# State-space output weights regrouped through an ACT copy, feed-forward down products spread over all PSUM banks, and related reordering of ACT, SP and DVE work

A Trainium2 kernel in raw Bass, reviewed for correctness before it was run.

## The reference

~~~python
import math
import jax, jax.numpy as jnp
from jax import lax
import numpy as np
D_MODEL = 1024
BATCH = 1
SEQ = 1024
DEPTH = 2
SSM_WIDTH = D_MODEL // 2
SSM_GROUP = 16
SSM_GROUPS = SSM_WIDTH // SSM_GROUP
SSM_STATE = 64
DT_MIN = 1e-3
DT_MAX = 1e-1
N_HEADS = 8
QK_NOPE = 64
QK_ROPE = 32
QK_DIM = QK_NOPE + QK_ROPE
V_DIM = 64
Q_LORA = 256
KV_LORA = 128
ROPE_BASE = 10000.0
Q_BLOCK = 128
D_FF = -(-8 * D_MODEL // (3 * 256)) * 256
N_MOD = 6
EPS = 1e-6
IN_SIZES = (SSM_WIDTH, Q_LORA, KV_LORA, QK_ROPE, D_MODEL, D_MODEL)
IN_COLS = SSM_WIDTH + Q_LORA + KV_LORA + QK_ROPE + 2 * D_MODEL
kernel_name = "hybrid_s5_mla_adaln_trunk"
def rms_norm(x, g):
    xf = x.astype(jnp.float32)
    y = xf * lax.rsqrt(jnp.mean(xf * xf, axis=-1, keepdims=True) + EPS)
    return (y * g.astype(jnp.float32)).astype(x.dtype)
def rope(x, cos, sin):
    x1, x2 = jnp.split(x, 2, axis=-1)
    return jnp.concatenate([x1 * cos - x2 * sin, x2 * cos + x1 * sin], axis=-1)
def _ssm_combine(left, right):
    a1r, a1i, b1r, b1i = left
    a2r, a2i, b2r, b2i = right
    return (a2r * a1r - a2i * a1i,
            a2r * a1i + a2i * a1r,
            a2r * b1r - a2i * b1i + b2r,
            a2r * b1i + a2i * b1r + b2i)
def s5_mixer(u, a_re, a_im, log_dt, b_re, b_im, c_re, c_im, d_skip, w_glu, b_glu):
    f32 = jnp.float32
    bsz, L, _ = u.shape
    dt = jnp.exp(log_dt.astype(f32))[:, None]
    ar = a_re.astype(f32)
    ai = a_im.astype(f32)
    mag = jnp.exp(ar * dt)
    abar_re = mag * jnp.cos(ai * dt)
    abar_im = mag * jnp.sin(ai * dt)
    den = ar * ar + ai * ai
    nr = abar_re - 1.0
    ni = abar_im
    coef_re = ((nr * ar + ni * ai) / den)[..., None]
    coef_im = ((ni * ar - nr * ai) / den)[..., None]
    br = b_re.astype(f32)
    bi = b_im.astype(f32)
    bbar_re = coef_re * br - coef_im * bi
    bbar_im = coef_re * bi + coef_im * br
    ug = u.reshape(bsz, L, SSM_GROUPS, SSM_GROUP).astype(f32)
    bu_re = jnp.einsum('blgm,gpm->blgp', ug, bbar_re)
    bu_im = jnp.einsum('blgm,gpm->blgp', ug, bbar_im)
    a_seq_re = jnp.broadcast_to(abar_re[None, None], (1, L, SSM_GROUPS, SSM_STATE))
    a_seq_im = jnp.broadcast_to(abar_im[None, None], (1, L, SSM_GROUPS, SSM_STATE))
    _, _, h_re, h_im = lax.associative_scan(
        _ssm_combine, (a_seq_re, a_seq_im, bu_re, bu_im), axis=1)
    y = (jnp.einsum('blgp,gmp->blgm', h_re, c_re.astype(f32))
         - jnp.einsum('blgp,gmp->blgm', h_im, c_im.astype(f32))
         + d_skip.astype(f32).reshape(SSM_GROUPS, SSM_GROUP) * ug)
    y = jax.nn.gelu(y.reshape(bsz, L, SSM_WIDTH)).astype(u.dtype)
    return y * jax.nn.sigmoid(y @ w_glu + b_glu)
def mla_mixer(cq_in, ckv_in, kr_in, positions, cos, sin, q_norm_g, w_uq, kv_norm_g, w_uk, w_uv):
    bsz, L, _ = cq_in.shape
    cq = rms_norm(cq_in, q_norm_g)
    q = (cq @ w_uq).reshape(bsz, L, N_HEADS, QK_DIM)
    q = jnp.concatenate([q[..., :QK_NOPE],
                         rope(q[..., QK_NOPE:], cos[:, :, None], sin[:, :, None])], axis=-1)
    ckv = rms_norm(ckv_in, kv_norm_g)
    k_nope = (ckv @ w_uk).reshape(bsz, L, N_HEADS, QK_NOPE)
    v = (ckv @ w_uv).reshape(bsz, L, N_HEADS, V_DIM)
    k_pe = rope(kr_in[:, :, None, :], cos[:, :, None], sin[:, :, None])
    k = jnp.concatenate([k_nope, jnp.broadcast_to(k_pe, (bsz, L, N_HEADS, QK_ROPE))], axis=-1)
    scale = QK_DIM ** -0.5
    nb = L // Q_BLOCK
    qb = q.reshape(bsz, nb, Q_BLOCK, N_HEADS, QK_DIM).transpose(1, 0, 2, 3, 4)
    pb = positions.reshape(bsz, nb, Q_BLOCK).transpose(1, 0, 2)
    neg = jnp.finfo(jnp.float32).min
    def attend_block(args):
        qi, pi = args
        s = jnp.einsum('bqhd,bkhd->bhqk', qi, k).astype(jnp.float32) * scale
        mask = positions[:, None, None, :] <= pi[:, None, :, None]
        p = jax.nn.softmax(jnp.where(mask, s, neg), axis=-1).astype(v.dtype)
        return jnp.einsum('bhqk,bkhd->bqhd', p, v)
    o = lax.map(attend_block, (qb, pb))
    return o.transpose(1, 0, 2, 3, 4).reshape(bsz, L, N_HEADS * V_DIM)
def setup_inputs(seed: int = 0) -> dict:
    key = jax.random.key(seed)
    ks = jax.random.split(key, 32)
    nrm = jax.random.normal
    Lr = DEPTH
    G, P, M = SSM_GROUPS, SSM_STATE, SSM_GROUP
    x = nrm(ks[0], (BATCH, SEQ, D_MODEL), jnp.float32)
    c = nrm(ks[1], (BATCH, D_MODEL), jnp.float32)
    offset = jax.random.randint(ks[2], (BATCH, 1), 0, 4096, dtype=jnp.int32)
    positions = offset + jnp.arange(SEQ, dtype=jnp.int32)[None, :]
    n_idx = jnp.arange(P, dtype=jnp.float32)
    inv2 = 0.5 ** 0.5
    return {
        "x": x,
        "c": c,
        "positions": positions,
        "w_ada": nrm(ks[3], (Lr, D_MODEL, N_MOD * D_MODEL)) * (0.5 * D_MODEL ** -0.5),
        "b_ada": nrm(ks[4], (Lr, N_MOD * D_MODEL)) * 0.01,
        "norm1_g": 1.0 + 0.01 * nrm(ks[5], (Lr, D_MODEL)),
        "w_in": nrm(ks[6], (Lr, D_MODEL, IN_COLS)) * D_MODEL ** -0.5,
        "ssm_a_re": -0.5 * jnp.exp(0.02 * nrm(ks[7], (Lr, G, P))),
        "ssm_a_im": math.pi * n_idx[None, None, :] + 0.01 * nrm(ks[8], (Lr, G, P)),
        "ssm_log_dt": jax.random.uniform(ks[9], (Lr, G), jnp.float32, math.log(DT_MIN), math.log(DT_MAX)),
        "ssm_b_re": nrm(ks[10], (Lr, G, P, M)) * (inv2 * M ** -0.5),
        "ssm_b_im": nrm(ks[11], (Lr, G, P, M)) * (inv2 * M ** -0.5),
        "ssm_c_re": nrm(ks[12], (Lr, G, M, P)) * (inv2 * P ** -0.5),
        "ssm_c_im": nrm(ks[13], (Lr, G, M, P)) * (inv2 * P ** -0.5),
        "ssm_d": nrm(ks[14], (Lr, SSM_WIDTH)),
        "w_glu": nrm(ks[15], (Lr, SSM_WIDTH, SSM_WIDTH)) * SSM_WIDTH ** -0.5,
        "b_glu": nrm(ks[16], (Lr, SSM_WIDTH)) * 0.01,
        "w_a_out": nrm(ks[17], (Lr, SSM_WIDTH, D_MODEL)) * SSM_WIDTH ** -0.5,
        "q_norm_g": 1.0 + 0.01 * nrm(ks[18], (Lr, Q_LORA)),
        "w_uq": nrm(ks[19], (Lr, Q_LORA, N_HEADS * QK_DIM)) * Q_LORA ** -0.5,
        "kv_norm_g": 1.0 + 0.01 * nrm(ks[20], (Lr, KV_LORA)),
        "w_uk": nrm(ks[21], (Lr, KV_LORA, N_HEADS * QK_NOPE)) * KV_LORA ** -0.5,
        "w_uv": nrm(ks[22], (Lr, KV_LORA, N_HEADS * V_DIM)) * KV_LORA ** -0.5,
        "w_b_out": nrm(ks[23], (Lr, N_HEADS * V_DIM, D_MODEL)) * (N_HEADS * V_DIM) ** -0.5,
        "w_out": nrm(ks[24], (Lr, D_MODEL, D_MODEL)) * D_MODEL ** -0.5,
        "norm2_g": 1.0 + 0.01 * nrm(ks[25], (Lr, D_MODEL)),
        "w_gate": nrm(ks[26], (Lr, D_MODEL, D_FF)) * D_MODEL ** -0.5,
        "w_up": nrm(ks[27], (Lr, D_MODEL, D_FF)) * D_MODEL ** -0.5,
        "w_down": nrm(ks[28], (Lr, D_FF, D_MODEL)) * D_FF ** -0.5,
        "final_g": 1.0 + 0.01 * nrm(ks[29], (D_MODEL,)),
    }
def reference(x, c, positions, w_ada, b_ada, norm1_g, w_in, ssm_a_re, ssm_a_im, ssm_log_dt,
              ssm_b_re, ssm_b_im, ssm_c_re, ssm_c_im, ssm_d, w_glu, b_glu, w_a_out,
              q_norm_g, w_uq, kv_norm_g, w_uk, w_uv, w_b_out, w_out, norm2_g,
              w_gate, w_up, w_down, final_g):
    inv_freq = ROPE_BASE ** (-jnp.arange(0, QK_ROPE, 2, dtype=jnp.float32) / QK_ROPE)
    ang = positions.astype(jnp.float32)[..., None] * inv_freq
    cos = jnp.cos(ang).astype(x.dtype)
    sin = jnp.sin(ang).astype(x.dtype)
    split_pts = [int(s) for s in np.cumsum(IN_SIZES)[:-1]]
    c_act = jax.nn.silu(c)
    for l in range(DEPTH):
        mod = (c_act @ w_ada[l] + b_ada[l])[:, None, :]
        sh1, sc1, g1, sh2, sc2, g2 = jnp.split(mod, N_MOD, axis=-1)
        h = rms_norm(x, norm1_g[l]) * (1.0 + sc1) + sh1
        z = h @ w_in[l]
        u, cq_in, ckv_in, kr_in, gate_a, gate_b = jnp.split(z, split_pts, axis=-1)
        y_a = s5_mixer(u, ssm_a_re[l], ssm_a_im[l], ssm_log_dt[l], ssm_b_re[l], ssm_b_im[l],
                       ssm_c_re[l], ssm_c_im[l], ssm_d[l], w_glu[l], b_glu[l]) @ w_a_out[l]
        y_b = mla_mixer(cq_in, ckv_in, kr_in, positions, cos, sin, q_norm_g[l], w_uq[l],
                        kv_norm_g[l], w_uk[l], w_uv[l]) @ w_b_out[l]
        merged = jax.nn.sigmoid(gate_a) * y_a + jax.nn.sigmoid(gate_b) * y_b
        x = x + g1 * (merged @ w_out[l])
        h = rms_norm(x, norm2_g[l]) * (1.0 + sc2) + sh2
        x = x + g2 * ((jax.nn.silu(h @ w_gate[l]) * (h @ w_up[l])) @ w_down[l])
    return rms_norm(x, final_g)
_drawn_inputs = setup_inputs
def setup_inputs(seed=0):
    import zlib
    import numpy as np
    out = dict(_drawn_inputs(seed))
    spreads = {}
    factors = {'b_ada': 4.471,
     'norm1_g': 8.0,
     'ssm_a_re': 64.0,
     'ssm_a_im': 64.0,
     'ssm_log_dt': 64.0,
     'ssm_b_re': 64.0,
     'ssm_b_im': 64.0,
     'ssm_c_re': 64.0,
     'ssm_c_im': 64.0,
     'b_glu': 34.476,
     'q_norm_g': 8.0,
     'kv_norm_g': 8.0,
     'norm2_g': 8.0,
     'final_g': 33.738}
    for name, (base, spread) in spreads.items():
        noise = np.random.default_rng([zlib.crc32(name.encode()), seed]).standard_normal(out[name].shape)
        drawn = base * np.exp(spread * noise) if base else spread * noise
        out[name] = __import__('jax').numpy.asarray(drawn.astype(out[name].dtype))
    for name, factor in factors.items():
        out[name] = (out[name] * factor).astype(out[name].dtype)
    return out
~~~

## The kernel before

This version passed the check below.

Parts that the change does not touch are left out, as marked.

~~~python
from contextlib import ExitStack
import math
import numpy as np
import concourse.bass as bass
from concourse import mybir
from concourse.alu_op_type import AluOpType as ALU
ACT = mybir.ActivationFunctionType
F32 = mybir.dt.float32
F32R = mybir.dt.float32r
BF16 = mybir.dt.bfloat16
I32 = mybir.dt.int32
P = 128
EPS = 1e-6
QK_NOPE, QK_ROPE, V_DIM = 64, 32, 64
QK_DIM = QK_NOPE + QK_ROPE
MASK_UNIT = 2.0 ** 93
TWO_PI_PARTS = (6.28125, 0.0019350051879882812, 3.0199159819567e-07)
ROUND = 12582912.0
MAX_ANGLE = 3.1415925
ROPE_ROWS = 6
CONSTS = 5
SSM_GROUP, SSM_STATE = 16, 64
DVE_CONSTS = 6
# ... lines 24 to 55 left out
def state_space_rows(a_re, a_im, log_dt, b_re, b_im, c_re, c_im, d):
# ... lines 57 to 62 left out
    d_rows = np.tile(d.reshape(depth, groups, SSM_GROUP).transpose(0, 2, 1), (1, P // SSM_GROUP, 1))
# ... lines 64 to 67 left out
def trunk(nc, x, c, positions, pos_q, row_consts, state_space, rope_const, w_ada, w_in, w_glu, w_a_out, w_uq, w_uk, w_uv,
          w_b_out, w_out, w_gate, w_up, w_down, out):
    DEPTH, _, D = w_ada.shape
    SEQ = x.shape[1]
    KT = D // P
    TT = SEQ // P
    HALF = SEQ // 2
    SSM = w_glu.shape[1]
    G, N_STATE, M = SSM // SSM_GROUP, SSM_STATE, SSM_GROUP
    CH = 8
    NC = SEQ // CH
    Q_LORA, KV_LORA = w_uq.shape[1], w_uk.shape[1]
    HEADS = w_uk.shape[2] // QK_NOPE
    PAIRS = HEADS // 2
    FT = w_gate.shape[2] // P
    CHUNKS = FT // 2
    SPLIT = (0, SSM, SSM + Q_LORA, SSM + Q_LORA + KV_LORA, SSM + Q_LORA + KV_LORA + QK_ROPE)
    assert (D, SEQ, SSM, G, N_STATE, M, Q_LORA, KV_LORA, HEADS) == (1024, 1024, 512, 32, 64, 16, 256, 128, 8)
    assert CH * M == P and FT % 2 == 0 and CHUNKS % 2 == 1
    U_U = 0
    U_GATE = 4
    U_CKV, U_CQ, U_KR = 20, 21, 23
    LATENTS = ((2,), (0, 1))
    LATENT_ORDER = (2, 0, 1)
    Y_ORDER = (0, 2, 1, 3)
    LATENT_BANK = (0, 2, 4, 6)
    U_HEAD = 24
    U_GLU = 32
    U_MERGE = 34
    U_OUT = 42
    U_FFN = 50
    UNITS = U_FFN + 3 * FT
    assert UNITS % 2 == 0
    xs_dram = nc.dram_tensor("xs_scratch", (P, KT, SEQ), F32, kind="Internal").ap()
    gate_dram = nc.dram_tensor("gate_scratch", (2 * KT, P, SEQ), F32, kind="Internal").ap()
    u_dram = nc.dram_tensor("u_scratch", (G, M, CH, NC), F32, kind="Internal").ap()
    y_dram = nc.dram_tensor("y_scratch", (G, M, CH, NC), F32, kind="Internal").ap()
    mask_dram = nc.dram_tensor("mask_scratch", (P, TT, SEQ), BF16, kind="Internal").ap()
    rope_dram = nc.dram_tensor("rope_scratch", (2, P, SEQ), F32, kind="Internal").ap()
    c_dram = nc.dram_tensor("c_scratch", (1, D), F32, kind="Internal").ap()
    inv_dram = nc.dram_tensor("inv_scratch", (HEADS, SEQ), F32, kind="Internal").ap()
    ctx = ExitStack()
    with ctx:
# ... lines 111 to 147 left out
        K = 1024
# ... lines 149 to 175 left out
        LAT_SQ = (1, 0, 0)
# ... lines 177 to 220 left out
        where[0] = tables_at
        m_1 = sb("m_1", [P, 2, 4, CH, M])
        be = sb("be", [P, 2, 4, CH, M])
        m_tmp = sb("m_tmp", [P, 2, 4, CH, M])
        rot_b = sb("rot_b", [P, 2, 4, NC])
        h_st = sb("h_st", [P, 4, NC])
        h_sw = sb("h_sw", [P, 4, NC])
        d_col = sb("d_col", [P, G, M])
        assert where[0] <= tables_at + 24 * K
        place(8)
        yt = sb("yt", [P, 4, SEQ])
        y_lo_a = sb("y_lo_a", [P, 2, SEQ], F32R)
        place(32)
        y_hi = sb("y_hi", [P, 4, SEQ], F32R)
        glu_s = sb("glu_s", [P, 2, SEQ])
# ... lines 236 to 273 left out
        ps = ctx.enter_context(nc.psum_tensor("ps", [P, 8, 512], F32))
        def pair(b, lo=0, hi=P):
            return ps[lo:hi, b:b + 2, :].rearrange("p a b -> p (a b)")
        credits = []
        def count(name, per_layer, before=0, credit=0):
            counter = Count(ctx.enter_context(nc.semaphore(name)), per_layer, before + credit)
# ... lines 280 to 282 left out
        SLOT = 32 * (UNITS // 2)
# ... lines 284 to 366 left out
        ut_loaded = [count("ut0_loaded", 64 * 4), count("ut1_loaded", 64 * 4)]
        s5_tr = count("s5_tr", 8)
        s5_tr_ev = count("s5_tr_ev", 8)
        toe_col_mm = count("toe_col_mm", 8)
        toe_col_done = count("toe_col_done", 8)
        toe_loaded = count("toe_loaded", 16 * CH * 8)
        v_mm = count("v_mm", 8)
        rot_step = count("rot_step", 18 * 8, credit=1)
        y_gelu = count("y_gelu", 8, credit=1)
        y_hi_done = count("y_hi_done", 4)
        y_ready = count("y_ready", 4)
        glu_mm = count("glu_mm", 2)
        glu_sig = count("glu_sig", 4)
# ... lines 380 to 416 left out
        PLAIN = [(lambda t: t, lambda t: t)]
        HEAD = head_pieces(None)
# ... lines 419 to 426 left out
        KR = kr_pieces()
        def split_hi(act, l, n, q=0, pieces=PLAIN):
            s = n % 2
            act.wait_ge(raw_loaded[s].sem, raw_loaded[s].at(l, 32 * (n // 2 + 1)) + 32 * q)
# ... lines 431 to 434 left out
            last.then_inc(w_hi_done.sem, 1)
        def split_lo(pool, l, n, q=0, pieces=PLAIN):
            s = n % 2
            pool.wait_ge(w_hi_done.sem, w_hi_done.at(l, n + 1) + 2 * q)
# ... lines 439 to 461 left out
        STEPS = 2 * TT * PAIRS
        U_ORDER = ((2, 0), (2, 1), (0, 0), (0, 1), (1, 0), (1, 1), (3, 0), (3, 1))
        U_BANK = ((2, 3), (4, 5), (0, 1), (7, 6))
        U_TILES = (1, 3, 2, 0)
        U_FIRST = 4
        H_ORDER = [(0, k) for k in range(5)] + [(1, k) for k in range(5)] + [(t, k) for k in range(5, KT) for t in range(2)]
        def h_number(o, k):
            return H_ORDER.index((o, k)) if o < 2 else KT * o + k
        Y_STEPS = (STEPS - 4, STEPS - 2, STEPS + 2, STEPS + 3)
        QE, KE, QO, VS, KO = range(5)
# ... lines 472 to 488 left out
        def half_cols(t):
            return slice(t * HALF, (t + 1) * HALF)
        def tile_products(pe, s, bank, hi, lo, kts, n_cols=P, col=0, first=True, last=True):
            kts = list(kts)
            view_h = whi[:, s, :].rearrange("p (k n) -> p k n", n=n_cols)
# ... lines 494 to 504 left out
        def _(sp):
# ... lines 506 to 518 left out
            for k in range(KT):
                sp.dma_start(x_sb[:, k, :], x[k * P:(k + 1) * P, :]).then_inc(x_in_loaded.sem, 16)
            for l in range(DEPTH):
                w_in_l = w_in[l]
# ... lines 523 to 551 left out
                def load_c():
# ... lines 553 to 555 left out
                    sp.dma_start(c_bc[:, :], c_dram.broadcast_to([P, D])).then_inc(c_loaded.sem, 16)
                def ut_load(b):
                    wait(sp, u_spilled, l, 64)
                    apart(sp)
# ... lines 560 to 577 left out
                for t in range(2 * KT + 4):
# ... lines 579 to 582 left out
                    if t < 2 * KT:
                        gate_unit(U_GATE + t, t)
                    else:
                        latent_unit(t - 2 * KT)
                    if 3 <= t < 2 * KT + 3:
                        ada_pair(t - 3)
                    if t >= 3 and t % 2 and (t - 3) // 2 < 8:
                        ut_load((t - 3) // 2)
                wait(sp, s5_pe, l, 9)
                apart(sp)
                for side, table in enumerate((tq, tk)):
                    sp.dma_start(table[:, :], rope_dram[side]).then_inc(rope_loaded.sem, 16)
                sp.dma_start(mask[:, :, :], mask_dram).then_inc(mask_loaded.sem, 16)
                def head_units(i):
# ... lines 597 to 607 left out
                def scales_out(i, head):
# ... lines 609 to 611 left out
                    sp.dma_start(inv_dram[n].rearrange("(t p) -> p t", p=P), row_inv[:, head, :],
                                 allow_slow_non_contiguous=True).then_inc(inv_stored.sem, 16)
                def scales_back(i, head):
                    n = 2 * i + head
# ... lines 616 to 727 left out
        def _(pool):
# ... lines 729 to 741 left out
            for l in range(DEPTH):
# ... lines 743 to 769 left out
                for n in range(U_U + 2, ahead + 1):
                    column_lo(n)
                wait(pool, s5_dve, l, S5_DVE_STEPS)
                wait(pool, tables_stored, l, 48)
                for b in range(8):
# ... lines 775 to 858 left out
                add_squares(l, 1, 0, KT - 1)
                split_lo(pool, l, U_FFN)
                add_squares(l, 1, 1, KT - 2)
                add_squares(l, 1, 1, KT - 1)
                apart(pool)
                with pool.Fori(0, CHUNKS - 1) as i:
                    for j in range(6):
                        split_lo(pool, l, U_FFN + 2 + j, 3 * i)
                for n in range(UNITS - 4, UNITS):
                    split_lo(pool, l, n)
                for k in range(1, KT):
                    add_squares(l + 1, 0, 0, k)
                for k in range(1, KT if l + 1 < DEPTH else KT - 1):
                    if k == 4 and l + 1 < DEPTH:
                        split_lo(pool, l + 1, U_U)
                    add_squares(l + 1, 0, 1, k)
        @block.tensor
        def _(pe):
# ... lines 877 to 909 left out
            for l in range(DEPTH):
                def u_products(k, steps):
# ... lines 912 to 914 left out
                    for ct, t in steps:
                        bank = U_BANK[ct][t]
                        if k == 0 and bank < 4:
                            wait(pe, dn_ev, l, bank - 3)
                        col = slice(kk * SSM + ct * P, kk * SSM + (ct + 1) * P)
                        last = products(pe, [ps[:, bank, :]], whi[:, n % 2, col], wlo[:, n % 2, col],
# ... lines 921 to 948 left out
                def batch_states(b):
# ... lines 950 to 958 left out
                    for g in range(4):
                        last = pe.matmul(ps[:, 6, g * M:(g + 1) * M], be[:, j, g, :, :].rearrange("p j m -> p (j m)"),
                                         c_n[:, first_group(b) + g, :], start=True, stop=True)
                    last.then_inc(toe_col_mm.sem, 1)
                def batch_outputs(b):
                    j = b % 2
                    wait(pe, mat_step, l, 6 * b + 6)
                    wait(pe, toe_loaded, l, 16 * CH * (b + 1))
                    wait(pe, rot_step, l, 18 * b + 18)
                    wait(pe, y_gelu, l, b)
                    for g in range(4):
                        o = ps[:, 7, g * P:(g + 1) * P]
                        pe.matmul(o, toe[:, j, :, :, g].rearrange("p r m -> p (r m)"), ut[:, j, g, :], start=True, stop=False)
                        last = pe.matmul(o, m_1[:, j, g, :, :].rearrange("p j m -> p (j m)"), h_st[:, g, :],
                                         start=False, stop=True)
                    last.then_inc(s5_pe.sem, 1)
                def s5_part(h):
                    b, part = divmod(h - S5_LAG[l], 4)
                    if 0 <= b < 8 and part != 2:
                        (batch_transposes, batch_states, None, batch_outputs)[part](b)
                def half_unit(u, b, half):
                    end = tile_products(pe, u % 2, b, h_hi, h_lo, [(k, k) for k in range(4 * half, 4 * half + 4)],
# ... lines 981 to 1035 left out
                def keys(i, t, bank):
                    s = (U_HEAD + 2 * i) % 2
                    products(pe, [ps[:, bank, :]], whi[:, s, 256:384], wlo[:, s, 256:384],
                             [halves(latn_hi, latn_lo, 2)[t]], True, True)[0].then_inc(side_mm.sem, 1)
                def values(i, t, bank):
                    s = (U_HEAD + 2 * i + 1) % 2
# ... lines 1042 to 1069 left out
                def transposes(T):
# ... lines 1071 to 1073 left out
                    for t in range(2):
# ... lines 1075 to 1080 left out
                        last.then_inc(pt_mm.sem, 1)
                def outputs(n, part):
                    i, m = divmod(n // 2, 4)
                    head = m // 2
                    if n % TT == 0:
                        wait(pe, side_out, l, 10 * i + 7 + part)
                    if part == 0:
                        if n % 2 == 0 and n:
# ... lines 1089 to 1177 left out
                def up_products(n, q, c_static, c_reg, tiles=(0, 1)):
                    for a in tiles:
                        for w_i in range(2):
                            b = 4 * a + 2 * w_i
                            u = n + 2 * a + w_i
                            unit_ready(pe, l, u, q)
                            if c_reg is not None:
                                if a == 0:
                                    pe.wait_ge(up_done.sem, up_done.at(l, 2 * c_static - 1) + c_reg * 2)
                                    pe.wait_ge(dn_ev.sem, dn_ev.at(l, 8 * (c_static - 2) + 7 + w_i) + c_reg * 8)
                                else:
                                    pe.wait_ge(up_done.sem, up_done.at(l, 2 * c_static) + c_reg * 2)
                            end = tile_products(pe, u % 2, b, h_hi, h_lo, [(k, k) for k in range(KT)])
                            end[1].then_inc(unit_used.sem, 1)
                def down_products(buf, n, q, c_static, c_reg, last_chunk):
                    pe.wait_ge(hid_ready.sem, hid_ready.at(l, 2 * c_static + 2) + c_reg * 2)
                    for d in range(2):
                        unit_ready(pe, l, n + d, q)
                        for nn in range(4):
                            t = 4 * d + nn
                            b = 2 * (t % 2)
                            if t < 2:
                                pe.wait_ge(up_done.sem, up_done.at(l, 2 * c_static + (2 if last_chunk else 3)) + c_reg * 2)
                                pe.wait_ge(dn_ev.sem, dn_ev.at(l, 8 * (c_static - 1) + 7 + t) + c_reg * 8)
                            else:
                                pe.wait_ge(dn_ev.sem, dn_ev.at(l, 8 * c_static + t - 1) + c_reg * 8)
                            s = (n + d) % 2
                            xs_h, xs_l = hid_hi[:, buf], hid_lo[:, buf]
                            for k in range(2):
                                col = k * 4 * P + nn * P
                                end = products(pe, [ps[:, b, :], ps[:, b + 1, :]], whi[:, s, col:col + P],
                                               wlo[:, s, col:col + P], halves(xs_h, xs_l, k), k == 0, k == 1)
                            end[1].then_inc((dn_mm if nn < 3 else unit_used).sem, 1)
                def first_up(w_i, t, ks):
                    for k in ks:
                        if k == 0 and t == 0:
# ... lines 1214 to 1237 left out
                for i in range((CHUNKS - 1) // 2):
                    for cc in range(2):
                        n = U_FFN + 4 + 6 * cc
                        up_products(n, 6 * i, 1 + cc, 2 * i)
                        down_products(cc, n + 4, 6 * i, cc, 2 * i, False)
                last_chunk = CHUNKS - 1
                wait(pe, hid_ready, l, 2 * last_chunk + 2)
                for half in range(2):
                    for t in range(KT):
                        n, d = 8 * half + t, t // 4
                        if half == 0 and t % 4 == 0:
                            unit_ready(pe, l, UNITS - 2 + d)
                        wait(pe, dn_ev, l, 8 * last_chunk + (n - 3 if n >= 4 else n // 2 - 1))
                        for k in range(2):
                            col = k * 4 * P + (t % 4) * P
                            end = products(pe, [ps[:, n % 4, :]], whi[:, d, col:col + P], wlo[:, d, col:col + P],
                                           [halves(hid_hi[:, 0], hid_lo[:, 0], k)[half]], k == 0, k == 1)
                        end[0].then_inc((unit_used if half and t % 4 == 3 else dn_mm).sem, 1)
                        if half and t == 2:
# ... lines 1257 to 1270 left out
        def _(act):
            def copy(dst, src):
                return act.activation(dst, src, ACT.Copy)
            act.wait_ge(dve_const.sem, DVE_CONSTS)
# ... lines 1275 to 1287 left out
            def norm_rows(l, o):
                wait(act, rb_mm, l, o + 1)
                copy(rb[:, half_cols(o % 2)], ps[:, 4 + o % 2, :]).then_inc(rb_ready.sem, 1)
            def hidden_hi(l, o, k):
                n = h_number(o, k)
                wait(act, t_ready, l, n + 1)
                act.activation(h_hi[:, k, half_cols(o % 2)], t_ring[:, n % 4, :], ACT.Identity,
                               bias=mod[:, 3 * (o // 2), k:k + 1]).then_inc(h_hi_done.sem, 1)
            act.wait_ge(x_in_loaded.sem, 16 * KT)
            square(0, 0, 0, 0)
            square(0, 0, 0, 1)
            act.wait_ge(angles_ready.sem, 1)
            act.activation(sin_t[:, :], ang[:, :], ACT.Sin).then_inc(act_const.sem, 1)
            act.activation(ang_k[:, :], half[:, :], ACT.Sin).then_inc(act_const.sem, 1)
            for k in range(2, KT):
                square(0, 0, 0, k)
# ... lines 1304 to 1319 left out
            for l in range(DEPTH):
                act.dma_start(xs_dram, x_sb[:, :, :]).then_inc(x_spilled.sem, 16)
                hidden_hi(l, 0, 3)
                norm_std(l, 1)
                hidden_hi(l, 0, 4)
                norm_rows(l, 1)
                for o, k in H_ORDER[5:]:
                    hidden_hi(l, o, k)
                    if (o, k) == (0, 5):
                        split_hi(act, l, U_U + 2)
                split_hi(act, l, U_U + 3)
                wait(act, s5_loaded, l, 16)
                act.activation(sm[:, S_DT, :], ldt, ACT.Exp).then_inc(s5_act.sem, 1)
                if l == 0:
                    for k in range(KT):
                        mask_block(k)
                wait(act, s5_dve, l, S5_EXP_READY)
                act.activation(sm[:, S_MAG:S_MAG + 2, :], sm[:, S_AD:S_AD + 2, :], ACT.Exp).then_inc(s5_act.sem, 1)
                wait(act, s5_dve, l, S5_ANGLES_READY)
                act.activation(trig[:, :, :], sm[:, 0:6, :], ACT.Sin).then_inc(s5_act.sem, 1)
                split_hi(act, l, U_GATE)
                wait(act, x_spilled, l, 16)
                for n, (ct, side) in enumerate(U_ORDER):
                    if n < CH - 1:
                        wait(act, u_mm, l, n + 1)
                    else:
                        wait(act, unit_used, l, U_GATE)
                    copy(u_t[:, ct, half_cols(side)], ps[:, U_BANK[ct][side], :]).then_inc(z_act.sem, 1)
                    if side:
                        wait(act, z_act, l, n + 1)
# ... lines 1350 to 1352 left out
                def batch_transposed(b):
                    wait(act, s5_tr, l, b + 1)
                    copy(mt[:, b % 2, :, :], ps[:, 4, :].rearrange("p (g n) -> p g n", g=4)).then_inc(s5_tr_ev.sem, 1)
                def batch_toeplitz(b):
                    wait(act, toe_col_done, l, b + 1)
                    for r in range(CH):
                        act.dma_start(toe[0:P - r * M, b % 2, r, :, :], toe_col[r * M:P, :, :]).then_inc(toe_loaded.sem, 16)
                def batch_outputs(b):
                    wait(act, s5_pe, l, b + 2)
                    if b >= 2:
                        wait(act, y_stored[b % 2], l, 64 * (b // 2))
                    act.activation(y_sb[:, b % 2, :, :], ps[:, 7, :].rearrange("p (g c) -> p g c", g=4),
                                   ACT.Gelu_apprx_tanh).then_inc(y_gelu.sem, 1)
                    wait(act, y_gelu, l, b + 1)
                    for g in range(4):
                        act.dma_start(y_dram[first_group(b) + g].rearrange("m r c -> r m c"), y_sb[:, b % 2, g, :])\
                            .then_inc(y_stored[b % 2].sem, 16)
                def s5_part(h):
                    b, part = divmod(h - S5_LAG[l], 4)
                    if 0 <= b < 8:
                        if part == 0:
                            batch_transposed(b)
                        elif part == 1:
                            batch_toeplitz(b)
                        elif part == 3:
                            batch_outputs(b)
                for t in range(2 * KT):
                    s5_part(2 * t)
                    if t < 2 * KT:
                        split_hi(act, l, U_GATE + t + 2)
                    wait(act, unit_used, l, U_GATE + t + 1)
                    if t >= 2:
                        wait(act, gst_spilled[t % 2], l, 16 * (t // 2))
                    act.activation(gst[:, t % 2, :], pair(2 * (t % 2)), ACT.Sigmoid).then_inc(z_act.sem, 1)
                    wait(act, z_act, l, 9 + t)
                    act.dma_start(gate_dram[t], gst[:, t % 2, :]).then_inc(gst_spilled[t % 2].sem, 16)
# ... lines 1389 to 1399 left out
                def latent_scale(side):
                    wait(act, lat_rb_mm, l, side + 1)
                    copy(lat_rb[side][:, :], pair(2 * side)).then_inc(lat_rb_ready.sem, 1)
                def latent_hi(n):
                    wait(act, lat_t, l, n + 1)
                    copy(latn_hi[:, LATENT_ORDER[n], :], lat[LATENT_ORDER[n]][:, :]).then_inc(lat_hi_done.sem, 1)
                wait(act, u_spilled, l, 64)
                s5_part(4 * KT)
# ... lines 1408 to 1410 left out
                for h in range(4 * KT + 2, 4 * KT + 4):
                    s5_part(h)
                split_hi(act, l, U_CKV + 3, 0, KR)
                latent(1)
                latent_rms(0)
                s5_part(4 * KT + 4)
                latent(2)
                s5_part(4 * KT + 5)
                latent_scale(0)
                latent_rms(1)
                split_hi(act, l, U_CKV + 4, 0, HEAD)
                latent_hi(0)
                latent_scale(1)
                latent_hi(1)
                latent_hi(2)
                split_hi(act, l, U_HEAD + 1, 0, HEAD)
                def rotary_key(head):
                    wait(act, kr_done, l, 3)
                    copy(k_hi[64:P, head, :], kr_t[64:P, 0, :]).then_inc(kr_hi_done.sem, 1)
                def query_hi(kind, i, t):
                    head = 1 if kind == QO else 0
                    wait(act, side_out, l, side_number(kind, i, t) + 1)
                    copy(q_hi[:, head, half_cols(t)], q_f[:, half_cols(t)]).then_inc(q_hi_done.sem, 1)
                def key_hi(kind, i, t, bank):
                    head = 1 if kind == KO else 0
                    wait(act, side_mm, l, side_number(kind, i, t) + 1)
                    copy(k_hi[0:64, head, half_cols(t)], ps[64 * head:64 * head + 64, bank, :]).then_inc(k_hi_done.sem, 1)
                def value_hi(i, t, bank):
                    wait(act, side_mm, l, side_number(VS, i, t) + 1)
                    copy(v_st[:, 4 * t:4 * t + 4, 0::3, :], ps[:, bank, :].rearrange("p (k a n) -> p k a n", k=4, a=2))\
                        .then_inc(v_hi_done.sem, 1)
                def head_part(M):
# ... lines 1443 to 1447 left out
                    wait(act, pv_mm, l, 2 * (M + 1))
                    copy(o_un[rows, half_cols(m % 2)], ps[rest, 6, :]).then_inc(o_part.sem, 1)
                def head_hi(i, head):
                    rows = slice(64 * head, 64 * head + 64)
                    wait(act, o_norm, l, 2 * i + head + 1)
                    copy(o_hi[rows, i, :], o_un[rows, :]).then_inc(o_hi_done.sem, 1)
                for t in range(2):
                    query_hi(QE, 0, t)
# ... lines 1456 to 1464 left out
                for step in range(STEPS + 5):
# ... lines 1466 to 1474 left out
                    if 2 <= step < STEPS + 2:
                        T = step - 2
# ... lines 1477 to 1500 left out
                    if step in Y_STEPS:
                        n = Y_STEPS.index(step)
                        wait(act, s_mm, l, STEPS - TT if n < 2 else STEPS)
                        wait(act, yt_loaded, l, 16 * CH)
                        copy(y_hi[:, Y_ORDER[n], :], yt[:, Y_ORDER[n], :]).then_inc(y_hi_done.sem, 1)
                def glu_hi(n):
                    wait(act, glu_mul, l, n + 1)
                    copy(yg_hi[:, n, :], glu_s[:, n % 2, :]).then_inc(yg_hi_done.sem, 1)
                for n in range(4):
                    if n % 2:
# ... lines 1511 to 1534 left out
                for part, tiles in enumerate((slice(0, 2), slice(2, KT))):
                    act.dma_start(x_sb[:, tiles, :], xs_dram[:, tiles, :]).then_inc(x_back[part].sem, 16)
                for n in range(KT - 2):
                    split_hi(act, l, U_OUT + n + 2)
                    wait(act, wo_ev, l, n + 1)
                    if n == 0:
                        for part in x_back:
                            wait(act, part, l, 16)
                    for t in range(2):
                        square(l, 1, t, n)
# ... lines 1545 to 1563 left out
                for k in range(KT):
                    hidden_hi(l, 3, k)
                def up_part(n, q, c_static, c_reg, buf):
                    for a in range(2):
                        split_hi(act, l, n + 2 * a + 2, q)
                        act.wait_ge(unit_used.sem, unit_used.at(l, n + 2 * a + 1) + 2 * q)
                        act.wait_ge(hid_ready.sem, hid_ready.at(l, max(2 * (c_static - 1) + a + 1, 0)) + 2 * c_reg)
                        act.activation(silu[:, a, :], pair(4 * a), ACT.Silu).then_inc(silu_done.sem, 1)
                        split_hi(act, l, n + 2 * a + 3, q)
                        act.wait_ge(up_done.sem, up_done.at(l, 2 * c_static + a + 1) + 2 * c_reg)
                        copy(hid_hi[:, buf, a, :], silu[:, a, :]).then_inc(hid_hi_done.sem, 1)
                up_part(U_FFN, 0, 0, 0, 0)
                apart(act)
# ... lines 1577 to 1582 left out
                def last_square(t, k):
                    wait(act, dn_ev, l, KT * (CHUNKS - 1 + t) + k + 1)
                    square(l + 1, 0, t, k)
                for k in range(KT):
# ... lines 1587 to 1604 left out
        def _(dve):
# ... lines 1606 to 1617 left out
            def ada_product(l, n, m, rows=ada_raw, factors=c_bc):
                k = n % KT
                wait(dve, ada_loaded[k % 2], l, 16 * (n // 2 + 1))
                apart(dve)
                row_products(mod[:, m, k:k + 1], rows[:, k % 2, :], factors[:, :]).then_inc(ada_used.sem, 1)
            def modulation(l, n, m, bias):
                wait(dve, ada_used, l, KT * (n + 1))
                apart(dve)
                dve.tensor_tensor(mod[:, m, :], mod[:, m, :], bias, ALU.add).then_inc(mod_ready.sem, 1)
            dve.wait_ge(pool_const.sem, 2)
            dve.wait_ge(act_const.sem, 1)
# ... lines 1629 to 1668 left out
            for n in range(2 * KT):
                k, m = divmod(n, 2)
                dve.wait_ge(rows_loaded[n % 4].sem, 16 * (n // 4 + 1))
                row_products(mod[:, m, k:k + 1], ada_rows[:, n % 4, :], first_c[:, :]).then_inc(rows_used.sem, 1)
                if n == 5:
                    rope_tables()
# ... lines 1675 to 1688 left out
            dve.scalar_tensor_tensor(a1[:, :], mod[:, 1, :], 1.0, cols[:, 0, ROW_N1:ROW_N1 + KT], ALU.add, ALU.mult)\
                .then_inc(a1_ready.sem, 1)
            def weight_lo(l, n):
                s = n % 2
                wait(dve, w_hi_done, l, n + 1)
# ... lines 1694 to 1721 left out
            for l in range(DEPTH):
                dve.tensor_copy(pcol[:, :], cols[:, l, :]).then_inc(pcol_ready.sem, 1)
                wait(dve, pcol_ready, l, 1)
                n_s5 = [0]
                def s5(inst, linked=True):
                    inst.then_inc(s5_dve.sem, 1)
                    n_s5[0] += 1
                    if linked:
                        wait(dve, s5_dve, l, n_s5[0])
                if l:
                    weight_lo(l, U_U + 1)
# ... lines 1733 to 1744 left out
                v = [sm[:, t, :] for t in range(S_SCI + 1)]
                wait(dve, s5_act, l, 1)
                s5(dve.tensor_tensor(v[S_AD], ar, v[S_DT], ALU.mult))
                s5(dve.tensor_scalar(v[S_AD8], v[S_AD], float(CH), None, ALU.mult))
# ... lines 1749 to 1756 left out
                s5(dve.tensor_scalar(c_n[:, :, :], c_st[:, :, :], nsgn[:, :], None, ALU.mult), False)
                wait(dve, s5_act, l, 3)
                cosines = trig[:, 1::2, :]
                s5(dve.tensor_tensor(cosines, cosines, cosines, ALU.mult))
# ... lines 1761 to 1827 left out
                def states(b):
# ... lines 1829 to 1834 left out
                    wait(dve, toe_col_mm, l, b + 1)
                    wait(dve, toe_loaded, l, 16 * CH * b)
                    dve.tensor_tensor(toe_col[:, :, :].rearrange("p m g -> p g m"), d_col[:, first_group(b):first_group(b) + 4, :],
                                      ps[:, 6, 0:4 * M].rearrange("p (g m) -> p g m", g=4), ALU.add)\
# ... lines 1839 to 1852 left out
                n_rot = [0]
                def rot(inst, linked=True):
                    inst.then_inc(rot_step.sem, 1)
                    n_rot[0] += 1
# ... lines 1857 to 1899 left out
                wait(dve, rope_loaded, l, 32)
                dve.tensor_tensor(kr_t[64:P, 0, :], pair(6, 0, 64), tk[0:64, :], ALU.mult).then_inc(kr_done.sem, 1)
                dve.tensor_tensor(kr_t[64:P, 1, :], pair(6, 64, P), tk[64:P, :], ALU.mult).then_inc(kr_done.sem, 1)
                def key_rotated():
                    wait(dve, kr_done, l, 2)
# ... lines 1905 to 1943 left out
                for step in range(STEPS + 5):
# ... lines 1945 to 1955 left out
                    if 2 <= step < STEPS + 2:
                        T = step - 2
# ... lines 1958 to 1984 left out
                with dve.Fori(0, 4) as i:
                    for j in range(2):
                        dve.wait_ge(unit_used.sem, unit_used.at(l, U_MERGE + j + 1) + 2 * i)
                        dve.wait_ge(gl_loaded.sem, gl_loaded.at(l, 32 * (j + 1)) + 64 * i)
                        dve.tensor_tensor(m_ab[:, 0, :], pair(4 * j), gl[:, 0, :], ALU.mult).then_inc(mg_step.sem, 1)
                        dve.tensor_tensor(m_ab[:, 1, :], pair(4 * j + 2), gl[:, 1, :], ALU.mult).then_inc(mg_free.sem, 1)
                        dve.wait_ge(mg_step.sem, mg_step.at(l, 2 * j + 1) + 4 * i)
                        dve.wait_ge(mg_free.sem, mg_free.at(l, j + 1) + 2 * i)
# ... lines 1993 to 2023 left out
                norm_inverse(l, 3)
                for k in range(6, KT):
                    hidden_lo(l, 2, k)
                hidden_scaled(l, 3, 0)
                for k in range(KT):
                    hidden_lo(l, 3, k)
                def up_part(n, q, c_static, c_reg, buf, after_first=None):
                    for a in range(2):
                        dve.wait_ge(unit_used.sem, unit_used.at(l, n + 2 * a + 2) + 2 * q)
                        dve.wait_ge(silu_done.sem, silu_done.at(l, 2 * c_static + a + 1) + 2 * c_reg)
                        dve.tensor_tensor(silu[:, a, :], silu[:, a, :], pair(4 * a + 2), ALU.mult).then_inc(up_done.sem, 1)
                        dve.wait_ge(hid_hi_done.sem, hid_hi_done.at(l, 2 * c_static + a + 1) + 2 * c_reg)
                        lo_of(hid_lo[:, buf, a, :], silu[:, a, :], hid_hi[:, buf, a, :]).then_inc(hid_ready.sem, 1)
                        if a == 0 and after_first:
                            after_first()
                def down_part(n, q, c_static, c_reg, next_mod=None):
                    for t in range(KT):
# ... lines 2041 to 2043 left out
                                       cols[:, l + 1, m * KT:(m + 1) * KT])
                        if t % 4 < 3:
                            dve.wait_ge(dn_mm.sem, dn_mm.at(l, 6 * c_static + 3 * (t // 4) + t % 4 + 1) + 6 * c_reg)
                        else:
                            dve.wait_ge(unit_used.sem, unit_used.at(l, n + t // 4 + 1) + 2 * q)
                        dve.wait_ge(dn_ev.sem, dn_ev.at(l, 8 * (c_static - 1) + t + 1) + 8 * c_reg)
                        dve.scalar_tensor_tensor(x_sb[:, t, :], pair(2 * (t % 2)), mod[:, 5, t:t + 1], x_sb[:, t, :],
                                                 ALU.mult, ALU.add).then_inc(dn_ev.sem, 1)
                up_part(U_FFN, 0, 0, 0, 0)
                if l + 1 < DEPTH:
                    wait(dve, c_loaded, l, 32)
                apart(dve)
                for i in range((CHUNKS - 1) // 2):
# ... lines 2057 to 2069 left out
                def last_down(t, k):
                    n = 8 * t + k
                    if t and k % 4 == 3:
                        wait(dve, unit_used, l, UNITS - 1 + k // 4)
                    else:
                        wait(dve, dn_mm, l, 6 * (CHUNKS - 1) + n + 1 - (n > 11))
                    if t == 0:
                        wait(dve, dn_ev, l, KT * (CHUNKS - 2) + k + 1)
                    x_tile = x_sb[:, k, half_cols(t)]
                    dve.scalar_tensor_tensor(x_tile, ps[:, n % 4, :], mod[:, 5, k:k + 1], x_tile, ALU.mult, ALU.add)\
                        .then_inc(dn_ev.sem, 1)
                for k in range(KT):
                    last_down(0, k)
# ... lines 2083 to 2109 left out
WEIGHTS = ("w_ada", "w_in", "w_glu", "w_a_out", "w_uq", "w_uk", "w_uv", "w_b_out", "w_out", "w_gate", "w_up", "w_down")
def kernel(**inputs):
# ... lines 2112 to 2128 left out
    args = [nc.dram_tensor(name, a.shape, mybir.dt.from_np(a.dtype), kind="ExternalInput").ap()
            for name, a in arrays.items()]
    out = nc.dram_tensor("out", arrays["in_x"].shape, F32, kind="ExternalOutput").ap()
# ... lines 2132 to 2135 left out
~~~

## The change

The Toeplitz weights of each state-space batch are copied on ScalarE into `toe_g`, laid out by group, so that TensorE loads contiguous columns instead of columns four elements apart. The feed-forward down products rotate over four bank pairs instead of two, so TensorE runs further ahead of the DVE evacuation. One low-part split moves from GpSimd to DVE. On ACT, the `U_GATE` split, the sine, the last Gelu and the last output stores move, and the `ut` loads on SP follow `S5_LAG`, to shorten waits.

~~~diff
--- before.py
+++ after.py
@@ -225,8 +225,9 @@
         rot_b = sb("rot_b", [P, 2, 4, NC])
         h_st = sb("h_st", [P, 4, NC])
         h_sw = sb("h_sw", [P, 4, NC])
         d_col = sb("d_col", [P, G, M])
+        toe_g = sb("toe_g", [P, 4, CH, M])
         assert where[0] <= tables_at + 24 * K
         place(8)
         yt = sb("yt", [P, 4, SEQ])
         y_lo_a = sb("y_lo_a", [P, 2, SEQ], F32R)
@@ -369,8 +370,9 @@
         s5_tr_ev = count("s5_tr_ev", 8)
         toe_col_mm = count("toe_col_mm", 8)
         toe_col_done = count("toe_col_done", 8)
         toe_loaded = count("toe_loaded", 16 * CH * 8)
+        toe_ready = count("toe_ready", 8)
         v_mm = count("v_mm", 8)
         rot_step = count("rot_step", 18 * 8, credit=1)
         y_gelu = count("y_gelu", 8, credit=1)
         y_hi_done = count("y_hi_done", 4)
@@ -585,10 +587,11 @@
                     else:
                         latent_unit(t - 2 * KT)
                     if 3 <= t < 2 * KT + 3:
                         ada_pair(t - 3)
-                    if t >= 3 and t % 2 and (t - 3) // 2 < 8:
-                        ut_load((t - 3) // 2)
+                    b, odd = divmod(t - 1 - S5_LAG[l] // 2, 2)
+                    if 0 <= b < 8 and not odd:
+                        ut_load(b)
                 wait(sp, s5_pe, l, 9)
                 apart(sp)
                 for side, table in enumerate((tq, tk)):
                     sp.dma_start(table[:, :], rope_dram[side]).then_inc(rope_loaded.sem, 16)
@@ -862,10 +865,10 @@
                 add_squares(l, 1, 1, KT - 1)
                 apart(pool)
                 with pool.Fori(0, CHUNKS - 1) as i:
                     for j in range(6):
-                        split_lo(pool, l, U_FFN + 2 + j, 3 * i)
-                for n in range(UNITS - 4, UNITS):
+                        split_lo(pool, l, U_FFN + 3 + j, 3 * i)
+                for n in range(UNITS - 3, UNITS):
                     split_lo(pool, l, n)
                 for k in range(1, KT):
                     add_squares(l + 1, 0, 0, k)
                 for k in range(1, KT if l + 1 < DEPTH else KT - 1):
@@ -962,14 +965,14 @@
                     last.then_inc(toe_col_mm.sem, 1)
                 def batch_outputs(b):
                     j = b % 2
                     wait(pe, mat_step, l, 6 * b + 6)
-                    wait(pe, toe_loaded, l, 16 * CH * (b + 1))
+                    wait(pe, toe_ready, l, b + 1)
                     wait(pe, rot_step, l, 18 * b + 18)
                     wait(pe, y_gelu, l, b)
                     for g in range(4):
                         o = ps[:, 7, g * P:(g + 1) * P]
-                        pe.matmul(o, toe[:, j, :, :, g].rearrange("p r m -> p (r m)"), ut[:, j, g, :], start=True, stop=False)
+                        pe.matmul(o, toe_g[:, g, :, :].rearrange("p r m -> p (r m)"), ut[:, j, g, :], start=True, stop=False)
                         last = pe.matmul(o, m_1[:, j, g, :, :].rearrange("p j m -> p (j m)"), h_st[:, g, :],
                                          start=False, stop=True)
                     last.then_inc(s5_pe.sem, 1)
                 def s5_part(h):
@@ -1183,25 +1186,25 @@
                             unit_ready(pe, l, u, q)
                             if c_reg is not None:
                                 if a == 0:
                                     pe.wait_ge(up_done.sem, up_done.at(l, 2 * c_static - 1) + c_reg * 2)
-                                    pe.wait_ge(dn_ev.sem, dn_ev.at(l, 8 * (c_static - 2) + 7 + w_i) + c_reg * 8)
+                                    pe.wait_ge(dn_ev.sem, dn_ev.at(l, 8 * (c_static - 2) + 5 + w_i) + c_reg * 8)
                                 else:
                                     pe.wait_ge(up_done.sem, up_done.at(l, 2 * c_static) + c_reg * 2)
+                                    pe.wait_ge(dn_ev.sem, dn_ev.at(l, 8 * (c_static - 2) + 7 + w_i) + c_reg * 8)
                             end = tile_products(pe, u % 2, b, h_hi, h_lo, [(k, k) for k in range(KT)])
                             end[1].then_inc(unit_used.sem, 1)
                 def down_products(buf, n, q, c_static, c_reg, last_chunk):
                     pe.wait_ge(hid_ready.sem, hid_ready.at(l, 2 * c_static + 2) + c_reg * 2)
                     for d in range(2):
                         unit_ready(pe, l, n + d, q)
                         for nn in range(4):
                             t = 4 * d + nn
-                            b = 2 * (t % 2)
-                            if t < 2:
-                                pe.wait_ge(up_done.sem, up_done.at(l, 2 * c_static + (2 if last_chunk else 3)) + c_reg * 2)
-                                pe.wait_ge(dn_ev.sem, dn_ev.at(l, 8 * (c_static - 1) + 7 + t) + c_reg * 8)
+                            b = 2 * (t % 4)
+                            if t < 4:
+                                pe.wait_ge(up_done.sem, up_done.at(l, 2 * c_static + 3 + t // 2) + c_reg * 2)
                             else:
-                                pe.wait_ge(dn_ev.sem, dn_ev.at(l, 8 * c_static + t - 1) + c_reg * 8)
+                                pe.wait_ge(dn_ev.sem, dn_ev.at(l, 8 * c_static + t - 3) + c_reg * 8)
                             s = (n + d) % 2
                             xs_h, xs_l = hid_hi[:, buf], hid_lo[:, buf]
                             for k in range(2):
                                 col = k * 4 * P + nn * P
@@ -1246,9 +1249,9 @@
                     for t in range(KT):
                         n, d = 8 * half + t, t // 4
                         if half == 0 and t % 4 == 0:
                             unit_ready(pe, l, UNITS - 2 + d)
-                        wait(pe, dn_ev, l, 8 * last_chunk + (n - 3 if n >= 4 else n // 2 - 1))
+                        wait(pe, dn_ev, l, 8 * last_chunk + (n - 3 if n >= 4 else n // 2 - 3))
                         for k in range(2):
                             col = k * 4 * P + (t % 4) * P
                             end = products(pe, [ps[:, n % 4, :]], whi[:, d, col:col + P], wlo[:, d, col:col + P],
                                            [halves(hid_hi[:, 0], hid_lo[:, 0], k)[half]], k == 0, k == 1)
@@ -1332,15 +1335,16 @@
                 act.activation(sm[:, S_DT, :], ldt, ACT.Exp).then_inc(s5_act.sem, 1)
                 if l == 0:
                     for k in range(KT):
                         mask_block(k)
+                split_hi(act, l, U_GATE)
                 wait(act, s5_dve, l, S5_EXP_READY)
                 act.activation(sm[:, S_MAG:S_MAG + 2, :], sm[:, S_AD:S_AD + 2, :], ACT.Exp).then_inc(s5_act.sem, 1)
-                wait(act, s5_dve, l, S5_ANGLES_READY)
-                act.activation(trig[:, :, :], sm[:, 0:6, :], ACT.Sin).then_inc(s5_act.sem, 1)
-                split_hi(act, l, U_GATE)
                 wait(act, x_spilled, l, 16)
                 for n, (ct, side) in enumerate(U_ORDER):
+                    if n == 2:
+                        wait(act, s5_dve, l, S5_ANGLES_READY)
+                        act.activation(trig[:, :, :], sm[:, 0:6, :], ACT.Sin).then_inc(s5_act.sem, 1)
                     if n < CH - 1:
                         wait(act, u_mm, l, n + 1)
                     else:
                         wait(act, unit_used, l, U_GATE)
@@ -1356,14 +1360,20 @@
                 def batch_toeplitz(b):
                     wait(act, toe_col_done, l, b + 1)
                     for r in range(CH):
                         act.dma_start(toe[0:P - r * M, b % 2, r, :, :], toe_col[r * M:P, :, :]).then_inc(toe_loaded.sem, 16)
+                def batch_by_group(b):
+                    wait(act, toe_loaded, l, 16 * CH * (b + 1))
+                    copy(toe_g[:, :, :, :], toe[:, b % 2, :, :, :].rearrange("p r m g -> p g r m")).then_inc(toe_ready.sem, 1)
                 def batch_outputs(b):
                     wait(act, s5_pe, l, b + 2)
                     if b >= 2:
                         wait(act, y_stored[b % 2], l, 64 * (b // 2))
                     act.activation(y_sb[:, b % 2, :, :], ps[:, 7, :].rearrange("p (g c) -> p g c", g=4),
                                    ACT.Gelu_apprx_tanh).then_inc(y_gelu.sem, 1)
+                    if b < 7:
+                        outputs_away(b)
+                def outputs_away(b):
                     wait(act, y_gelu, l, b + 1)
                     for g in range(4):
                         act.dma_start(y_dram[first_group(b) + g].rearrange("m r c -> r m c"), y_sb[:, b % 2, g, :])\
                             .then_inc(y_stored[b % 2].sem, 16)
@@ -1373,14 +1383,19 @@
                         if part == 0:
                             batch_transposed(b)
                         elif part == 1:
                             batch_toeplitz(b)
+                        elif part == 2:
+                            batch_by_group(b)
                         elif part == 3:
                             batch_outputs(b)
                 for t in range(2 * KT):
-                    s5_part(2 * t)
-                    if t < 2 * KT:
-                        split_hi(act, l, U_GATE + t + 2)
+                    turn = (2 * t - S5_LAG[l]) % 4
+                    if turn == 0:
+                        s5_part(2 * t)
+                    split_hi(act, l, U_GATE + t + 2)
+                    if turn == 2:
+                        s5_part(2 * t)
                     wait(act, unit_used, l, U_GATE + t + 1)
                     if t >= 2:
                         wait(act, gst_spilled[t % 2], l, 16 * (t // 2))
                     act.activation(gst[:, t % 2, :], pair(2 * (t % 2)), ACT.Sigmoid).then_inc(z_act.sem, 1)
@@ -1414,16 +1429,17 @@
                 latent(1)
                 latent_rms(0)
                 s5_part(4 * KT + 4)
                 latent(2)
-                s5_part(4 * KT + 5)
                 latent_scale(0)
                 latent_rms(1)
+                s5_part(4 * KT + 5)
                 split_hi(act, l, U_CKV + 4, 0, HEAD)
                 latent_hi(0)
                 latent_scale(1)
                 latent_hi(1)
                 latent_hi(2)
+                outputs_away(7)
                 split_hi(act, l, U_HEAD + 1, 0, HEAD)
                 def rotary_key(head):
                     wait(act, kr_done, l, 3)
                     copy(k_hi[64:P, head, :], kr_t[64:P, 0, :]).then_inc(kr_hi_done.sem, 1)
@@ -2026,8 +2042,9 @@
                     hidden_lo(l, 2, k)
                 hidden_scaled(l, 3, 0)
                 for k in range(KT):
                     hidden_lo(l, 3, k)
+                weight_lo(l, U_FFN + 2)
                 def up_part(n, q, c_static, c_reg, buf, after_first=None):
                     for a in range(2):
                         dve.wait_ge(unit_used.sem, unit_used.at(l, n + 2 * a + 2) + 2 * q)
                         dve.wait_ge(silu_done.sem, silu_done.at(l, 2 * c_static + a + 1) + 2 * c_reg)
@@ -2046,9 +2063,9 @@
                             dve.wait_ge(dn_mm.sem, dn_mm.at(l, 6 * c_static + 3 * (t // 4) + t % 4 + 1) + 6 * c_reg)
                         else:
                             dve.wait_ge(unit_used.sem, unit_used.at(l, n + t // 4 + 1) + 2 * q)
                         dve.wait_ge(dn_ev.sem, dn_ev.at(l, 8 * (c_static - 1) + t + 1) + 8 * c_reg)
-                        dve.scalar_tensor_tensor(x_sb[:, t, :], pair(2 * (t % 2)), mod[:, 5, t:t + 1], x_sb[:, t, :],
+                        dve.scalar_tensor_tensor(x_sb[:, t, :], pair(2 * (t % 4)), mod[:, 5, t:t + 1], x_sb[:, t, :],
                                                  ALU.mult, ALU.add).then_inc(dn_ev.sem, 1)
                 up_part(U_FFN, 0, 0, 0, 0)
                 if l + 1 < DEPTH:
                     wait(dve, c_loaded, l, 32)
~~~

## The check

The check is the build for the chip, then a run in the instruction-level simulator with its race detector on. The run must end, and the outputs must be finite and agree with the reference within bounds. The ways it can end:

A. it passes
B. a data race: two accesses to the same memory (SBUF, PSUM or DRAM) that nothing orders, a PSUM bank conflict among them
C. a semaphore race: a wait that different increments can meet, or an increment or clear that is not ordered with a wait and can change what the wait sees
D. deadlock or hang: instructions wait on each other for ever, whether the build finds the cycle, the simulator stops, or the run times out
E. NaN or inf turns up in an output or on the way
F. wrong values: finite, but they differ from the reference by more than the check allows
G. a read of memory that was never written or still holds another tile's data, or an access out of bounds
H. the build refuses the kernel: no space, an operand or instruction that the hardware rules do not allow, or a check of the builder such as low-precision accumulation
I. the chip stops the program with an error

## The review, before the run

**PSUM banks in the feed-forward part.** TensorE runs up(1), down(0), up(2), down(1) and so on.
- Down(c) writes pair `2 * (t % 4)`, and DVE reads `pair(2 * (t % 4))`, so the two match.
- For t<4 the last users are the readers of up(c+1). Tiles 0 and 1 need `up_done` 2c+3, and tiles 2 and 3 need 2c+4. `2 * c_static + 3 + t // 2` gives exactly that. ACT's Silu read is covered because DVE waits on `silu_done` first.
- For t>=4 the evacuation of t-4 is needed, which is 8c+t-3, as written.
- Up(c) follows down(c-2). Banks 0 and 2 were last read at t=4 and t=5 (counts +5, +6), and banks 4 and 6 at t=6 and t=7 (+7, +8). Both new waits match, so dropping the `dn_ev` wait for t<4 is covered by TensorE order.
- In the last chunk, banks 0-1 and 2-3 were last read at t=4 and t=5 of down(9), counts 77 and 78. `n // 2 - 3` gives 80-3 and 80-2.
- Negative arguments to `dn_ev.at` are not new. DVE already reaches -7 in chunk 0.
- Banks 4-7 are now also used by down(9). By n=10 of the last chunk TensorE has waited for `dn_ev` 87, past all of down(9).

**`toe_g`.**
- Space: 4+4+4+4+2+2+2 KiB is 22 KiB. The new 2 KiB reaches exactly the asserted 24 KiB.
- Read after write: PE waits on `toe_ready` b+1. There are eight increments per layer against `count("toe_ready", 8)`.
- Write after read with one buffer: ACT's `batch_outputs(b-1)` waits on `s5_pe` b+1 before `batch_by_group(b)`.
- The `toe` slot is refilled for b+2 only after ACT has seen `s5_pe` b+2, which follows the copy.
- The later `tk` load waits on `s5_pe` 9, after the last read of `toe_g`.
- The regrouped view keeps (r m) column order. `toe` is filled by an ACT-queue DMA from fp32, and a cast would need SWDGE by the Trainium skill's DMA page. So `toe` is fp32 and the copy keeps the values.
- All 128 partitions of `toe` were already read by the old matmul, so they are initialised.

**Low split of `U_FFN + 2`.** Pool now covers 53..112 and then 113..115, and DVE covers 52. No unit is missed or done twice. DVE's wait needs only unit 50 used, and every hidden low part comes earlier on DVE. Units 52 (DVE) and 53 (pool) are unordered. That is safe if the ready counters are per slot, as `raw_loaded[s]` is. The old mix of pool for `U_U` and DVE for `U_U + 1` suggests they are.

**Waiting cycles: the least trusted place.** Three orders depend on code that is not visible.
- `batch_by_group` runs after `split_hi(act, l, U_GATE + t + 2)`, which presumably waits for unit `U_GATE + t`. PE's matching `batch_outputs` is at h=2t+1. This holds if that part follows the unit's second half, and would lock if it sat between the halves. The half-unit structure favours the first order.
- With a lag of 6, `s5_part(4 * KT + 5)` is the Gelu that frees bank 7. It now follows `latent_scale(0)` and `latent_rms(1)`. The key-rotary product uses `pair(6)`, so PE must issue the sums and broadcast that ACT awaits before that product. The hand-made placement points to knowledge of this order.
- The sine now waits for `u_mm` 2, so the low part of unit 3 must not depend on the sine. Pool runs `column_lo` up to `ahead` before waiting for `S5_DVE_STEPS`, so this holds as long as `ahead` is at least 3.

**Other checks.**
- `turn` covers parts 0 and 2 for an even lag; `S5_LAG[l] // 2` assumes evenness as well.
- With lag 4 the `ut_load` schedule is the old one. With lag 6, b=7 falls at t=18 of 20.
- `outputs_away(7)` follows the Gelu of batch 7 for either lag, and `y_stored` still counts 64 per batch.
- The order of the three `s5_act` increments is kept.

Chances: A 0.64, B 0.08, C 0.05, D 0.16, E 0.01, F 0.02, G 0.01, H 0.02, I 0.01.
Forecast: A.

## The result

The version failed with a semaphore race.

~~~text
SemaphoreRace: Pool (I-1941) increments semaphore 103:w_lo_done from 54 to 55 and is not ordered after SP (I-651)'s wait for it >= 54, which can be met by DVE (I-22961) (incremented it to 54) and also by this update: on hardware the wait may pass after either.
~~~

## The repair

A later version passed the same check. Against the failing version:

~~~diff
--- before.py
+++ after.py
@@ -857,18 +857,19 @@
                     split_lo(pool, l, U_OUT + n + 2)
                     if n:
                         for t in range(2):
                             add_squares(l, 1, t, n)
                 add_squares(l, 1, 0, KT - 2)
                 add_squares(l, 1, 0, KT - 1)
                 split_lo(pool, l, U_FFN)
                 add_squares(l, 1, 1, KT - 2)
                 add_squares(l, 1, 1, KT - 1)
+                wait(pool, w_lo_done, l, U_FFN + 3)
                 apart(pool)
                 with pool.Fori(0, CHUNKS - 1) as i:
                     for j in range(6):
                         split_lo(pool, l, U_FFN + 3 + j, 3 * i)
                 for n in range(UNITS - 3, UNITS):
                     split_lo(pool, l, n)
                 for k in range(1, KT):
                     add_squares(l + 1, 0, 0, k)
                 for k in range(1, KT if l + 1 < DEPTH else KT - 1):
~~~

## Why

The fault is one semaphore counted up by two engines with nothing to order them. The change moves the low split of unit `U_FFN + 2` to DVE with `weight_lo(l, U_FFN + 2)`. It starts Pool's loop one unit later, at `split_lo(pool, l, U_FFN + 3 + j, 3 * i)`. The tool names one count for both engines, `w_lo_done`.

With FT = 22, `UNITS` is 116 and `U_FFN` is 50, so DVE makes unit 52 and Pool's loop begins at unit 53. A wait on `w_lo_done` takes a position in the unit order as "all units up to this one". That holds only if no later unit's increment can come before one of theirs.

Before the change, Pool did both 52 and 53, and its own order gave this. After it, DVE waits on `wait(dve, w_hi_done, l, n + 1)`. Pool waits on `pool.wait_ge(w_hi_done.sem, w_hi_done.at(l, n + 1) + 2 * q)`. Both follow ACT's high parts. ACT does 52 before 53, but neither low split waits for the other.

Counting units from zero, unit 52 would bring the count to 53 and unit 53 to 54. The message has DVE reaching 54 and Pool 55, and 54 lies within the first layer. This fits one count made before unit 0. The line that creates `w_lo_done` is not printed, so that offset is inferred.

Read so, the events are:
1. SP waits for at least 54, meaning that unit 52 is done. It presumably does so to refill the raw buffer of slot 0.
2. In the simulated run DVE's unit 52 gives 54, and Pool's unit 53 then gives 55.
3. Unit 53 sits in the other slot (`s = n % 2`), so its split need not follow SP's wait, and the message finds no such order.
4. Had Pool finished first, its increment would have made 54. SP's wait would have passed with unit 52 unfinished.

A second reading is that there is no offset, Pool's unit 53 came before DVE's unit 52, and the named increment is unit 54. The evidence does not exclude it, though a complaint at the value 53 would then be expected first. The cause is the same.

The repair is one line before Pool's loop: `wait(pool, w_lo_done, l, U_FFN + 3)`. It holds Pool until units 0 to 52 are counted, DVE's unit 52 among them. Every later Pool increment then follows DVE's, so on the first reading Pool's unit 53 can no longer supply the value SP waits for.

This cures the fault. It adds a real order between the two increments, and any other wait that takes this position as unit 52 gains the same guarantee. The version with it passed the same check. The printed repair has no other line. It leaves `toe_g`, the bank rotation, the moved sine and the moved stores as they were, so none of these was the cause.

Not settled: which engine makes the low part of unit 51, what SP does after its wait, and why the existing mix of Pool for `U_U` and DVE for `U_U + 1` was already in order. The lines for these are not printed.

## On a chip

Yes, it could do harm if Pool's unit 53 finished before DVE's unit 52: the wait would pass early, and SP could presumably refill the raw slot that DVE is still reading, giving wrong weights. The Trainium skill's big-picture page says that engines run in parallel and synchronize only through semaphores, and no wait in the printed code orders these two increments. In ACT's code `split_hi` for unit 52 comes before the first Silu and that for unit 53 after it, so DVE normally has a lead and the harm would depend on timing.

## The review in hindsight

The review found the right pair and then closed it on an assumption: "Units 52 (DVE) and 53 (pool) are unordered. That is safe if the ready counters are per slot, as `raw_loaded[s]` is." The declaration of `w_lo_done` is left out above, so this could not be confirmed. The closer model was in print, though.

`w_hi_done`, the sibling count for the high parts, is one semaphore without a slot index. It is waited on by whole unit number, in `w_hi_done.at(l, n + 1) + 2 * q` and `wait(dve, w_hi_done, l, n + 1)`. The per-slot count has a different form, `raw_loaded[s].at(l, 32 * (n // 2 + 1))`. With a low-part count built like its sibling, two unordered producers are a semaphore race wherever a wait takes a threshold between them.

The next step was weak as well: "The old mix of pool for `U_U` and DVE for `U_U + 1` suggests they are." That mix, in a version that passed, is just as consistent with one shared count whose two increments were ordered in lines that are left out. The review then named waiting cycles as the least trusted place and gave C a chance of 0.05, while it held an admitted unordered pair whose safety rested on a guess.

## What to carry to other kernels

When one item of a numbered sequence moves to another engine, find the semaphore that counts the sequence and ask what now orders the neighbouring increments. A threshold on a shared count means "items up to n are done" only if no later item's increment can come before one of theirs, and waits on the inputs alone need not give that order between two engines. One wait on the count itself, placed before the other engine resumes, was enough here.
